# A change to a kernel

A Trainium2 kernel in raw Bass. Each change is traced through the code before it is run; then its result is given, and at the end why.

## The inputs

From the reference program:

~~~python
D_MODEL = 1024
BATCH = 1
SEQ = 128
DEPTH = 2
DEC_BATCH = 1
DEC_SEQ = 256
PAST_LEN = 128
GRID_W = 64
N_EVEN = (DEPTH + 1) // 2
N_ODD = DEPTH // 2
D_A = D_MODEL // 2
D_B = D_MODEL - D_A
A_HEADS = 4
A_DK = D_A // A_HEADS
A_DV = D_A // A_HEADS
B_HEADS = 8
B_DH = D_B // B_HEADS
NA_ROWS = 8
NA_COLS = 16
CHUNK = 32
Q_BLOCK = 128
CONV_W = 3
D_FF = ((8 * D_MODEL // 3 + 127) // 128) * 128
N_MOD = 9
AB_IN = 5 * D_A + 3 * D_B
EPS = 1e-6
LB_MAX = 1.0 - 1e-4
kernel_name = "hybrid_hgrn2_natten_shortconv_diffusion_step"
_drawn_inputs = setup_inputs
def setup_inputs(seed: int = 0) -> dict:
    key = jax.random.key(seed)
    ks = jax.random.split(key, 24)
    D = D_MODEL
    def nrm(k, shape, s):
        return jax.random.normal(k, shape, jnp.float32) * s
    return {
        'x_prompt': nrm(ks[0], (BATCH, SEQ, D), 1.0),
        'x_sample': nrm(ks[1], (DEC_BATCH, DEC_SEQ, D), 1.0),
        'c': nrm(ks[2], (DEC_BATCH, D), 1.0),
        'state_hgrn': nrm(ks[3], (DEC_BATCH, N_EVEN, 2, A_HEADS, A_DK, A_DV), 0.5),
        'cache_k': nrm(ks[4], (DEC_BATCH, N_EVEN, B_HEADS, PAST_LEN, B_DH), 1.0),
        'cache_v': nrm(ks[5], (DEC_BATCH, N_EVEN, B_HEADS, PAST_LEN, B_DH), 1.0),
        'c_ctx': nrm(ks[6], (D,), 1.0),
        'mod_w': nrm(ks[7], (DEPTH, D, N_MOD * D), D ** -0.5),
        'mod_b': nrm(ks[8], (DEPTH, N_MOD * D), 0.02),
        'norm_pre': 1.0 + nrm(ks[9], (DEPTH, 3, D), 0.02),
        'norm_post': 1.0 + nrm(ks[10], (DEPTH, 3, D), 0.02),
        'ffn_w_in': nrm(ks[11], (DEPTH, 2, D, 2 * D_FF), D ** -0.5),
        'ffn_w_out': nrm(ks[12], (DEPTH, 2, D_FF, D), D_FF ** -0.5),
        'ab_w_in': nrm(ks[13], (N_EVEN, D, AB_IN), D ** -0.5),
        'ab_w_out': nrm(ks[14], (N_EVEN, D_A + D_B, D), (D_A + D_B) ** -0.5),
        'a_lb': nrm(ks[15], (N_EVEN, 2, D_A), 1.0),
        'a_gnorm': 1.0 + nrm(ks[16], (N_EVEN, A_DV), 0.02),
        'b_rpb': nrm(ks[17], (N_EVEN, B_HEADS, 2 * NA_ROWS - 1, 2 * NA_COLS - 1), 0.1),
        'cv_w_in': nrm(ks[18], (N_ODD, D, 3 * D), D ** -0.5),
        'cv_conv': nrm(ks[19], (N_ODD, CONV_W, D), CONV_W ** -0.5),
        'cv_w_out': nrm(ks[20], (N_ODD, D, D), D ** -0.5),
    }
def setup_inputs(seed=0):
    import zlib
    import numpy as np
    out = dict(_drawn_inputs(seed))
    spreads = {}
    factors = {'norm_post': 2.95, 'a_gnorm': 4.979, 'b_rpb': 5.025}
    for name, (base, spread) in spreads.items():
        noise = np.random.default_rng([zlib.crc32(name.encode()), seed]).standard_normal(out[name].shape)
        drawn = base * np.exp(spread * noise) if base else spread * noise
        out[name] = __import__('jax').numpy.asarray(drawn.astype(out[name].dtype))
    for name, factor in factors.items():
        out[name] = (out[name] * factor).astype(out[name].dtype)
    return out
~~~

## The kernel

This version passes the check below. Parts that the changes do not touch are left out, as marked.

~~~python
from contextlib import ExitStack
import numpy as np
import concourse.bass as bass
from concourse import mybir
P = 128
D_MODEL, SEQ, DEC_SEQ, DEPTH = 1024, 128, 256, 2
NT = SEQ + DEC_SEQ
GROUPS = ((0, SEQ), (SEQ, NT))
KD = D_MODEL // P
D_FF = 2816
KF = D_FF // P
D_A = D_MODEL // 2
# ... lines 13 to 16 left out
TOKS = NT // P
# ... lines 18 to 36 left out
SUBLAYERS = (("ffn", 0), ("even", 0), ("ffn", 1), ("ffn", 2), ("odd", 0), ("ffn", 3))
# ... lines 38 to 75 left out
    return np.eye(P, dtype=np.float32), masks, window[order]
# ... lines 77 to 87 left out
        elif s in SUMMED:
# ... lines 89 to 109 left out
def plan():
    stages, freed, place, split, mod, summed = {}, [], {}, 0, 0, 0
    for st, n in ring_order():
        if st not in stages:
            stages[st] = dict(m=split, q=mod)
        place[st, n] = len(freed)
        if st in SUMMED.values():
# ... lines 117 to 124 left out
    for st in stages:
        stages[st]["n"] = sum(1 for at in place if at[0] == st)
    return stages, freed, place
def trunk(nc, x_prompt, x_sample, c, state_hgrn, cache_k, cache_v, c_ctx, mod_w, mod_b, norm_pre, norm_post,
# ... lines 129 to 131 left out
    stages, freed, place = plan()
    ctx = ExitStack()
    with ctx:
        def sb(name, shape, dt=F32):
            return ctx.enter_context(nc.sbuf_tensor(name, shape, dt))
        def sem(name):
            return ctx.enter_context(nc.semaphore(name))
        X = sb("X", [P, KD, NT])
# ... lines 140 to 142 left out
        TT = sb("TT", [P, 4, NT])
# ... lines 144 to 149 left out
        IDENT = sb("IDENT", [P, P])
# ... lines 151 to 158 left out
        CA = sb("CA", [P, 6, KD, 2])
        CC = sb("CC", [P, 6, KD, 2])
        LBT = sb("LBT", [P, 4, 8])
        SMALL = sb("SMALL", [P, 3, 4])
        STAT = sb("STAT", [P, 8, TOKS])
        EPSC = sb("EPSC", [P, 16])[:, 0:1]
# ... lines 165 to 194 left out
        BQ, BK, BV = mix(0, 4, NT), mix(W15, 4, NT), mix(2 * W15, TOKS, 512)
# ... lines 196 to 199 left out
        STRIP = [ROWS[:, 0:STRIP_W], TT[:, 3, 0:STRIP_W]]
# ... lines 201 to 203 left out
        VT = mix(AT0 + 5 * W15, TOKS, 512)
        CKR = TT[:, :, :].rearrange("p a b -> p (a b)")[:, 0:512]
# ... lines 206 to 209 left out
        OUTM = mix(AT0 + 2 * W15, KD, NT)
        KS = G.rearrange("p h n -> p (h n)").rearrange("p (u t) -> p u t", u=UNITS)
        KJ = TT[:, :, :].rearrange("p a b -> p (a b)")
        KTOK = TT[:, :, :].rearrange("p a b -> p (a b)")[:, 0:1024].rearrange("p (h j t) -> p h j t", h=2, j=4)
        KOUT = SQ[:, :, :].rearrange("p a b -> p (a b)")[:, 0:512]
        CB, CG = mix(0, KD, PADDED), mix(KD * PADDED, KD, PADDED)
        U = mix(2 * KD * PADDED, 2, PADDED)
        Y = mix((2 * KD + 2) * PADDED, PADDED)
        OUTC = mix((2 * KD + 3) * PADDED + 1, KD, NT)
        XS = mix(0, TOKS, D_MODEL)
        XSQ = mix(TOKS * D_MODEL, TOKS, D_MODEL)
# ... lines 221 to 227 stand in the diff
        half_ready = sem("half_ready")
        half_used = sem("half_used")
# ... lines 230 to 233 left out
        mod_step, mod_reduced, mod_folded = sem("mod_step"), sem("mod_reduced"), sem("mod_folded")
        coef_ready = sem("coef_ready")
# ... lines 236 to 242 stand in the diff
        const_set, fold_set = sem("const_set"), sem("fold_set")
        x_set = sem("x_set")
        x_summed = sem("x_summed")
# ... lines 246 to 252 left out
        h_scaled = sem("h_scaled")
        h_full = sem("h_full")
        h_hi = sem("h_hi")
        h_ready = sem("h_ready")
# ... lines 257 to 312 left out
        def split_act(e, st, jj, nk, i=0):
            yield_b = []
            p, uses = ring_at(st, jj)
            for b in range(2):
                def half(b=b, H=2 * stages[st]["m"] + half_of(st, jj, b)):
                    if b == 0:
                        e.wait_ge(raw_landed[p], (i + uses + 1) * 16)
                    e.wait_ge(half_used, i * 12 + (H + 1))
                    e.activation(WH[:, H % 4, 0:nk, :], RAW[:, p, 0:nk, b * P:(b + 1) * P],
                                 ACT.Copy).then_inc(half_hi, 1)
                yield_b.append(half)
            return yield_b
        def split_dve(e, st, jj, nk, i=0):
            out = []
            p, _ = ring_at(st, jj)
            for b in range(2):
                def half(b=b, H=2 * stages[st]["m"] + half_of(st, jj, b)):
                    k = H % 4
                    e.wait_ge(half_hi, i * 12 + (H + 1))
                    e.tensor_tensor(WL[:, k, 0:nk, :], RAW[:, p, 0:nk, b * P:(b + 1) * P],
                                    WH[:, k, 0:nk, :].bitcast(F32), ALU.subtract).then_inc(half_ready, 1)
                out.append(half)
            return out
# ... lines 336 to 350 left out
        def pe_half(e, st, jj, xh, xl, nk, out, first, last, i=0, steps=None):
            H = 2 * stages[st]["m"] + jj
            e.wait_ge(half_ready, i * 12 + (H + 1))
# ... lines 354 to 360 left out
        def pe_four(e, st, outs, order, high_ready, ready, tail):
            H = 2 * stages[st]["m"]
            kh = [(H + b) % 4 for b in range(4)]
            for kk in order[:len(order) - tail]:
# ... lines 365 to 370 left out
                for b in range(4):
                    if first:
                        e.wait_ge(half_ready, H + b + 1)
# ... lines 374 to 389 left out
        def cols3(t):
            return t[:, 0:NT]
# ... lines 392 to 397 stand in the diff
            t = SUMS if q < SUMMED_IN else PARTS
            return t[:, 512 * (q % 2):512 * (q % 2) + 512].rearrange("p (c n) -> p c n", c=2)
# ... lines 400 to 415 left out
        def attention_proj(step):
            part = 4 * (step % 2)
            if any(step in (at, at + 1) for at in SIGMOIDS):
                return 12 + step // 2 + step % 2, range(KD)
# ... lines 420 to 439 left out
        def _(sp):
            def load(st, jj, src, nk, i=0):
                p, _ = ring_at(st, jj)
                return sp.dma_start(RAW[:, p, 0:nk, :], src).then_inc(raw_landed[p], 16)
            def wait_ring(g):
                if g >= RING:
                    kind, count = freed[g - RING]
                    if kind == "split":
                        sp.wait_ge(half_ready, count)
                    elif kind == "sum":
# ... lines 450 to 455 stand in the diff
            for n in range(2 * TOKS):
                b, t = divmod(n, TOKS)
                half = slice(b * 512, (b + 1) * 512)
                sp.wait_ge(y_ready, n + 1)
                sp.dma_start([y_prompt[0][:, half], y_sample[0, 0:P, half], y_sample[0, P:2 * P, half]][t],
                             rows_of(n)).then_inc(y_stored, 16)
            sp.wait_ge(y_stored, 32 * TOKS)
        @block.gpsimd
        def _(pool):
            pool.memset(ONES[:], 1.0)
# ... lines 466 to 480 stand in the diff
            pool.wait_ge(masks_landed, 16 * 2)
            pool.wait_ge(h_ready, 16)
# ... lines 483 to 510 left out
                at = slice(BLK * j, BLK * j + BLK)
                pool.tensor_copy(ATT[at, :, at], ATTD[at]).then_inc(att_near, 1)
            for s in range(2, 6):
# ... lines 514 to 520 stand in the diff
                    (PAR_CONV, cv_conv.rearrange("o w (t p) -> (o w t) p", p=P)),
                    (PAR_LB, a_lb.rearrange("o w (t p) -> (o w t) p", p=P)),
                    (PAR_GN, a_gnorm),
# ... lines 524 to 526 left out
            for r0, src in rows:
                done, n = 0, src.shape[0]
                while done < n:
                    tile, at = divmod(r0 + done, P)
                    k = min(n - done, P - at)
                    act.dma_start(PS[at:at + k, tile, :], src[done:done + k, :]).then_inc(setup_landed, 16)
# ... lines 533 to 541 stand in the diff
                           ACT.Silu).then_inc(cond_ready, 1)
            act.wait_ge(lb_step, 1)
# ... lines 544 to 559 left out
            def root(src, at, when):
                act.wait_ge(*when)
                act.activation(STAT[:, at, :], src, ACT.Sqrt, bias=EPSC[:, 0:1],
# ... lines 563 to 568 left out
            def open_cols_out(n):
                act.wait_ge(open_turned, n + 1)
                act.activation(MOD[:, 0:16, :].rearrange("p (c t) g -> p c t g", c=2)[:, :, 2 * n:2 * n + 2, :],
# ... lines 572 to 580 stand in the diff
                        if d:
# ... lines 582 to 599 stand in the diff
                B = bank[4 + d % 4]
                o2, y2 = (ACC[:], RSTD[:]) if d == 0 else (SQ[:, d % 2, :], TT[:, 2 + d % 2, :])
# ... lines 602 to 605 left out
                act.activation(o2, cols3(B), ACT.Square).then_inc(out_sq, 1)
# ... lines 607 to 612 left out
                for g, (t0, t1) in enumerate(GROUPS):
                    a = act.activation(y2[:, t0:t1], B[:, t0:t1], ACT.Square, scale=CC[:, s, d, g:g + 1])
                a.then_inc(out_sqy, 1)
            def tile_scaled(s, OUT, d):
                for g, (t0, t1) in enumerate(GROUPS):
                    a = act.activation(OUT[:, d, t0:t1], bank[4 + d % 4][:, t0:t1], ACT.Copy,
# ... lines 619 to 626 left out
            def turnover(s, OUT, n):
                st = f"out{s}"
                nxt = ahead(act, split_act, s, "out", n)
# ... lines 630 to 633 left out
                if s == 5:
# ... lines 635 to 639 left out
                    for at in range(2, 2 * TOKS):
# ... lines 641 to 648 left out
            def ffn(s):
                f, st = SUBLAYERS[s][1], f"in{s}"
                def pair(i, j):
# ... lines 652 to 654 left out
                    for b in range(2):
# ... lines 656 to 658 left out
                        act.activation(TT[:, b, :], cols3(bank[b]), ACT.Silu).then_inc(silu_done, 1)
# ... lines 660 to 684 left out
            def even(s):
                def proj(tau):
# ... lines 687 to 703 left out
                    if part == 4:
                        act.wait_ge(half_used, used(f"in{s}", tau // 2, tau % 2))
                        act.wait_ge(diag_mm, 3)
                        act.activation(G[:, q, :], cols3(B), ACT.Silu).then_inc(proj_out, 1)
# ... lines 708 to 720 left out
                    act.activation({0: QF, 1: FF, 2: FB}[part][:, q, :], cols3(B), ACT.Copy).then_inc(proj_out, 1)
# ... lines 722 to 749 left out
                for step in range(24 + 3):
# ... lines 751 to 762 left out
                    if u < 24:
                        act.wait_ge(s_max, 2 * u + 2)
                        n = NT if head_block(u)[1] else P
                        act.activation(TT[:, u % 3, 0:n], score_bank(u)[:, 0:n], ACT.Exp,
                                       bias=SMALL[:, 0, u % 4:u % 4 + 1], scale=DH ** -0.5,
                                       accum_out=SMALL[:, 1, u % 4:u % 4 + 1]).then_inc(s_exp, 1)
# ... lines 769 to 821 left out
                for h in range(HEADS_A):
# ... lines 823 to 831 left out
                    act.activation(SQ[:, h % 2, :], cols3(bank[h]), ACT.Square).then_inc(o_sq, 1)
                    act.activation(FF[:, h, :], cols3(bank[h]), ACT.Copy).then_inc(o_copied, 1)
# ... lines 834 to 842 left out
                for n in range(3):
                    for b in range(2):
                        ahead(act, split_act, s, "out", n)[b]()
                        out_tile(s, OUTM, f"out{s}", n, b, 2 * n + b)
                turnover(s, OUTM, 3)
            def odd(s):
                for tau in range(24):
                    if tau % 2 == 0:
                        for half in ahead(act, split_act, s, "in", tau // 2):
                            half()
                    d = tau % 8
                    if tau < 16:
                        act.wait_ge(half_used, used(f"in{s}", tau // 2, tau % 2))
                        dst = (CB if tau < 8 else CG)[:, d, :]
                        for g, (t0, t1) in enumerate(GROUPS):
                            a = act.activation(dst[:, t0 + 1 + g:t1 + 1 + g], bank[tau % 4][:, t0:t1], ACT.Copy)
# ... lines 859 to 863 left out
                for d in range(KD):
# ... lines 865 to 867 left out
                    for g, (t0, t1) in enumerate(GROUPS):
                        a = act.activation(HH[:, d, t0:t1], CG[:, d, t0 + 1 + g:t1 + 1 + g], ACT.Copy)
                    a.then_inc(cat_hi, 1)
                for n in range(3):
                    for b in range(2):
# ... lines 873 to 888 stand in the diff
            for s in range(6):
                {"ffn": ffn, "even": even, "odd": odd}[SUBLAYERS[s][0]](s)
        @block.vector
# ... lines 892 to 900 stand in the diff
            dve.tensor_tensor(LBT[:, 1, :], lb_in, lb_in, ALU.subtract).then_inc(lb_step, 1)
            dve.wait_ge(lb_step, 2)
            dve.reciprocal(LBT[:, 1, :], LBT[:, 0, :]).then_inc(lb_step, 1)
            dve.wait_ge(lb_step, 3)
            dve.tensor_tensor(LBT[:, 2, :], LBT[:, 0, :], LBT[:, 1, :], ALU.mult).then_inc(lb_step, 1)
            dve.wait_ge(lb_step, 4)
            dve.tensor_tensor(LBT[:, 3, :], LBT[:, 2, :], LBT[:, 2, :], ALU.subtract).then_inc(lb_step, 1)
            dve.wait_ge(lb_step, 5)
# ... lines 909 to 918 stand in the diff
                dve.tensor_tensor(m, m, PAR[:, 8 * g:8 * g + 8].rearrange("p (t g) -> p t g", g=1)
                                  .broadcast_to([P, 8, 2]), ALU.add).then_inc(coef_step, 1)
# ... lines 921 to 927 left out
                if part == 1:
                    c_ = dve.scalar_tensor_tensor(CA[:, b], m, 1.0, gain, ALU.add, ALU.mult)
                else:
                    c_ = dve.scalar_tensor_tensor(CC[:, b], m, HALF[b], gain, ALU.mult, ALU.mult)
                c_.then_inc(coef_ready, 1)
            def mod_sums(s, q, steps):
# ... lines 934 to 940 left out
                for kk in steps:
                    for g in range(2):
                        w, by = RAW[:, p, kk, :], COND[:, kk, g:g + 1]
                        if kk == 0:
                            x = dve.tensor_scalar(a[:, g, :], w, by, None, ALU.mult)
                        else:
                            dve.wait_ge(mod_step, 16 * n0 + 2 * kk + g - 1)
                            x = dve.scalar_tensor_tensor(a[:, g, :], w, by, a[:, g, :], ALU.mult, ALU.add)
                        x.then_inc(mod_step, 1)
                if steps[-1] == KD - 1:
# ... lines 951 to 953 left out
                    dve.tensor_reduce(RED[:, q, :], a.rearrange("p g (b i) -> p (g b) i", i=32), AX.X, ALU.add,
                                      apply_transpose=True).then_inc(mod_reduced, 1)
            def one_over(at, n):
# ... lines 957 to 978 stand in the diff
                dve.wait_ge(h_full, 8 * s + d + 1)
                dve.wait_ge(h_hi, 8 * s + d + 1)
                dve.tensor_tensor(HL[:, d, :], TT[:, 2 + d % 2, :], HH[:, d, :].bitcast(F32),
                                  ALU.subtract).then_inc(h_ready, 1)
            def add_terms(s, d, OUT):
                if d == 0 and s == 5:
                    return
                if d == 0:
# ... lines 987 to 989 left out
                    dve.tensor_tensor(ROOT[:], X[:, 0, :], OUT[:, 0, :], ALU.mult).then_inc(xy_done, 1)
                    dve.wait_ge(coef_ready, 3 * s + 3)
                    last = CC[:, s, 7, :].rearrange("p (g n) -> p g n", n=1).broadcast_to([P, 2, SUM_COLS])
                    dve.tensor_tensor(W7[:, :, 1, :], last, last, ALU.mult)
# ... lines 994 to 1001 left out
                dve.tensor_tensor(RSTD[:], RSTD[:], TT[:, 2 + d % 2, :], ALU.add).then_inc(y_added, 1)
                dve.wait_ge(out_done, 4 + 8 * s + d + 1)
                dve.wait_ge(xy_added, 6 * s + d - 1)
                dve.tensor_tensor(TT[:, 0, :], X[:, d, :], OUT[:, d, :], ALU.mult).then_inc(xy_done, 1)
                dve.wait_ge(xy_done, 8 * s + d + 1)
                dve.tensor_tensor(ROOT[:], ROOT[:], TT[:, 0, :], ALU.add).then_inc(xy_added, 1)
            def scaled_y(OUT, d):
                return OUT[:, d, :] if d else cols3(bank[3])
            def scale_y(s, OUT, d):
                dve.wait_ge(row_bcast, 2 * s + 2)
                dve.wait_ge(out_done, 4 + 8 * s + d + 1)
                dve.tensor_tensor(scaled_y(OUT, d), OUT[:, d, :], cols3(bank[4]), ALU.mult).then_inc(y_scaled, 1)
            def add_y(OUT, d, n):
                dve.wait_ge(y_scaled, n)
                dve.tensor_tensor(X[:, d, :], X[:, d, :], scaled_y(OUT, d), ALU.add).then_inc(x_new, 1)
            def turnover(s, OUT, n):
                if s not in SUMMED:
                    add_terms(s, 6, OUT)
                else:
                    split_dve(dve, f"in{s + 1}", 1, 8)[0]()
                if s < 5:
                    dve.wait_ge(out_sq, 8 * s + 8)
                    dve.tensor_tensor(TT[:, 1, :], X[:, 7, :], cols3(bank[7]), ALU.mult).then_inc(xy_done, 1)
                    if s not in SUMMED:
                        split_dve(dve, f"in{s + 1}", 1, 8)[0]()
                one_over(0, 2 * s + 2)
                if s == 5:
                    dve.wait_ge(rstd_done, 2 * s + 2)
                    for at in range(2 * TOKS):
                        dve.wait_ge(x_copied, at + 1)
                        dve.wait_ge(out_rows, at + 1)
                        dve.scalar_tensor_tensor(rows_of(at), bank[4 + at % 3][:], STAT[:, 1, at % TOKS:at % TOKS + 1],
                                                 rows_of(at), ALU.mult, ALU.add).then_inc(y_ready, 1)
                    return
                sum_y2, sum_xy = sum_out(bank[0], 1), sum_out(bank[1], 0)
                r, a, q = STAT[:, 1, :], STAT[:, 2, :], bank[2][:, 0:TOKS]
                dve.wait_ge(rstd_done, 2 * s + 2)
                dve.wait_ge(stat_done, 2 * s + 2)
                dve.tensor_tensor(a, sum_y2, r, ALU.mult).then_inc(sum_step, 1)
                dve.wait_ge(sum_step, 5 * s + 1)
                dve.scalar_tensor_tensor(q, sum_xy, 2.0, a, ALU.mult, ALU.add).then_inc(sum_step, 1)
                dve.wait_ge(sum_step, 5 * s + 2)
                dve.tensor_tensor(q, q, r, ALU.mult).then_inc(sum_step, 1)
                dve.wait_ge(sum_step, 5 * s + 3)
                dve.tensor_tensor(q, q, STAT[:, 4, :], ALU.add).then_inc(sum_step, 1)
                dve.wait_ge(sum_step, 5 * s + 4)
                dve.tensor_scalar(STAT[:, 4, :], q, 0.0, None, ALU.max).then_inc(sum_step, 1)
# ... lines 1049 to 1052 left out
                if s - 1 in SUMMED:
                    dve.wait_ge(mod_reduced, summed_before(s))
# ... lines 1055 to 1066 stand in the diff
                f, st = SUBLAYERS[s][1], f"in{s}"
                def pair(i, j):
                    nxt = [split_dve(dve, st, j + 2 + q, 8, i) for q in range(2)] if j < 20 else \
                        [split_dve(dve, f"out{s}", q, 8) for q in range(2)]
# ... lines 1071 to 1076 left out
                    for b in range(2):
# ... lines 1078 to 1082 left out
                        dve.tensor_tensor(TT[:, 2 + b, :], TT[:, b, :], cols3(bank[2 + b]),
                                          ALU.mult).then_inc(gated, 1)
                    for b in range(2):
                        dve.wait_ge(act_hi, i * 6 + (base + b + 1))
                        at = bass.ds(i * 6 + (j + b), 1)
                        dve.tensor_tensor(AL[:, at, :], TT[:, 2 + b:3 + b, :], AH[:, at, :].bitcast(F32),
# ... lines 1089 to 1095 left out
                for n in range(11):
                    nxt = ahead(dve, split_dve, s, "out", n)
# ... lines 1098 to 1104 left out
                    if q < summed_slots(s):
                        mod_sums(s, q, range(KD))
# ... lines 1107 to 1110 left out
            def even(s):
# ... lines 1112 to 1155 left out
                for step in range(24 + 1):
                    u = step
                    if u < 24:
# ... lines 1159 to 1171 left out
                        dve.tensor_scalar(top, top, DH ** -0.5, None, ALU.mult).then_inc(s_max, 1)
                    u = step - 1
                    if 0 <= u < 24:
# ... lines 1175 to 1178 left out
                        dve.tensor_scalar(TT[:, u % 3, 0:n], TT[:, u % 3, 0:n], SMALL[:, 2, u % 4:u % 4 + 1], None,
                                          ALU.mult).then_inc(p_ready, 1)
# ... lines 1181 to 1199 left out
                for j in range(3):
                    dve.tensor_tensor(flat(QB, j), flat(QF, j), flat(FB, j), ALU.mult).then_inc(qb_done, 1)
                for j in range(3):
                    dve.wait_ge(diag_mm, j + 1)
                    dve.wait_ge(qb_done, j + 1)
                    dve.tensor_tensor(flat(QF, j), flat(QF, j), flat(FF, j), ALU.mult).then_inc(q_gated, 1)
# ... lines 1206 to 1209 left out
                def totals(lv, j):
# ... lines 1211 to 1214 left out
                    dve.tensor_tensor(left, left, right, ALU.mult).then_inc(lvl_t, 1)
                for lv in range(LEVELS):
                    b = 1 << lv
                    for j in range(3):
# ... lines 1219 to 1224 left out
                        dve.tensor_tensor(k, k, two_totals(FF, FB, 512 * j, 256 // b, b, b, 0, b),
                                          ALU.mult).then_inc(lvl_k, 1)
                    for j in range(3):
                        dve.wait_ge(lvl_mm, 3 * lv + j + 1)
                        q = two_halves(QB, QF, 512 * j, 256 // b, b)
                        dve.tensor_tensor(q, q, two_totals(FB, FF, 512 * j, 256 // b, b, b, 0, b),
                                          ALU.mult).then_inc(lvl_q, 1)
# ... lines 1232 to 1261 left out
                for h in range(HEADS_A):
# ... lines 1263 to 1267 left out
                    dve.tensor_tensor(FF[:, h, :], FF[:, h, :], RSTD[:], ALU.mult).then_inc(o_step, 1)
                    dve.wait_ge(o_step, 3 * h + 2)
                    dve.scalar_tensor_tensor(FF[:, h, :], FF[:, h, :], PAR[:, PAR_GN:PAR_GN + 1], G[:, h, :],
                                             ALU.mult, ALU.mult).then_inc(o_step, 1)
                head_lo(HEADS_A - 1)
                dve.wait_ge(half_ready, 2 * stages[f"out{s}"]["m"] + 4)
# ... lines 1274 to 1278 left out
            def odd(s):
# ... lines 1280 to 1291 left out
                for tau in range(24):
# ... lines 1293 to 1319 left out
                    dve.tensor_scalar(y, U[:, d % 2, 1:1 + n], taps[1], None, ALU.mult).then_inc(conv_step, 1)
                    for q, w in enumerate((0, 2)):
                        dve.wait_ge(conv_step, 4 * d + 2 + q)
                        dve.scalar_tensor_tensor(y, U[:, d % 2, w:w + n], taps[w], y, ALU.mult,
# ... lines 1324 to 1326 left out
                    dve.tensor_tensor(CG[:, d, 1:1 + n], y, CB[:, d, 1:1 + n], ALU.mult).then_inc(conv_done, 1)
                for d in range(5, KD):
                    conv_lo(d)
                for n in range(3):
                    for b in range(2):
                        ahead(dve, split_dve, s, "out", n)[b]()
# ... lines 1333 to 1335 left out
            for d in range(2):
                dve.wait_ge(x_set, d + 1)
                dve.wait_ge(row_bcast, 1)
                scaled(0, d)
            def open_coefficients(n):
# ... lines 1341 to 1348 left out
                dve.scalar_tensor_tensor(CA[:, 0, 2 * n:2 * n + 2, :], m[:, 1], 1.0, gain, ALU.add,
                                         ALU.mult).then_inc(open_ready, 1)
            dve.sem_inc(coef_step, 2)
            dve.sem_inc(coef_ready, 2)
            dve.wait_ge(x_set, KD)
            for d in range(KD):
                if d % 2 == 0:
# ... lines 1356 to 1376 stand in the diff
                (p0, uses0), (p1, uses1) = ring_at(st, n), ring_at(st, n + 1)
                if q == 0 and steps[0] == 0:
# ... lines 1379 to 1385 left out
                for kk in steps:
                    for strip in range(4):
                        half = slice((strip % 2) * P, (strip % 2) * P + P)
                        mm = pe.matmul(bank[MOD_BANK[g]][32 * strip:32 * strip + 32, at:at + P], COND[:, kk, :],
                                       RAW[:, (p0, p1)[strip // 2], kk, half], start=(kk == 0), stop=(kk == KD - 1))
                if steps[-1] == KD - 1:
                    mm.then_inc(mod_used, 2)
            def mod_four(st, steps):
                g = first_group(st)
                slots = [ring_at(st, n) for n in range(4)]
                if steps[0] == 0:
                    for earlier in range(g - 1, -1, -1):
                        if MOD_BANK.get(earlier) == MOD_BANK[g]:
                            pe.wait_ge(mod_cols, earlier + 1)
                            break
                    for p, uses in slots:
                        pe.wait_ge(raw_landed[p], 16 * (uses + 1))
                for kk in steps:
                    for strip in range(4):
                        mm = pe.matmul(bank[MOD_BANK[g]][32 * strip:32 * strip + 32, 0:256], COND[:, kk, :],
                                       RAW[:, slots[strip][0], kk, :], start=(kk == 0), stop=(kk == KD - 1))
                if steps[-1] == KD - 1:
                    mm.then_inc(mod_used, 4)
            def open_piece(n):
# ... lines 1410 to 1414 left out
                for kk in range(KD):
                    for strip in range(4):
                        half = slice((strip % 2) * P, (strip % 2) * P + P)
                        mm = pe.matmul(bank[OPEN_BANK[n]][32 * strip:32 * strip + 32, 0:P], COND[:, kk, :],
                                       RAW[:, (p0, p1)[strip // 2], kk, half], start=(kk == 0), stop=(kk == KD - 1))
# ... lines 1420 to 1435 left out
            def fold(s, k):
# ... lines 1437 to 1444 left out
                else:
                    pe.wait_ge(gated, 2 + 22 * SUBLAYERS[s][1] + 22)
# ... lines 1447 to 1463 left out
            def first_four(s):
                steps = pe_four(pe, f"in{s}", [cols3(bank[b]) for b in range(4)], range(KD),
                                lambda kk: pe.wait_ge(h_hi, 8 * s + kk + 1),
                                lambda kk: pe.wait_ge(h_ready, 8 * s + kk + 1), 1)
# ... lines 1468 to 1494 left out
            def last_turnover(s):
# ... lines 1496 to 1498 left out
                for n in range(TOKS):
                    turned(X, n, 1, x_rows)
# ... lines 1501 to 1505 left out
                for n in range(TOKS):
                    turned(OUTF, n, 4, out_rows)
                for n in range(TOKS, 2 * TOKS):
                    pe.wait_ge(x_copied, n - 2)
                    turned(X, n, 1, x_rows)
                    if n == TOKS:
# ... lines 1512 to 1514 left out
            def turnover(s):
# ... lines 1516 to 1522 left out
                mod_four(st, range(1))
                pe.wait_ge(out_sq, 8 * s + 8)
                sums(bank[0], SQ[:, 1, :], lambda t: W7[:, group(t), :, :].rearrange("p k n -> p (k n)"),
                     lambda t: slice(2 * t * SUM_COLS, 2 * (t + 1) * SUM_COLS), closes=True).then_inc(stat_done, 1)
                mod_four(st, range(1, 2))
# ... lines 1528 to 1539 stand in the diff
                    base = 22 * f + j
                    if j == 0:
                        pe.wait_ge(silu_done, base + 2)
# ... lines 1543 to 1545 left out
                    for b in range(2):
                        pe.wait_ge(silu_done, i * 6 + (base + b + 1))
                        pe_half(pe, st, 2 * j + b, hh, hl, 8, cols3(bank[b]), True, True, i)
                        if s and j == 2 and b == 0:
                            mod_turn(between(s))
                    for b in range(2):
                        pe.wait_ge(gated, i * 6 + (base + b + 1))
                        pe_half(pe, st, 2 * j + 2 + b, hh, hl, 8, cols3(bank[2 + b]), True, True, i)
# ... lines 1554 to 1557 left out
                def half(i, h):
                    j, b = slot_of(st, h)
                    r, t = j % 3, (2 * (j // 3) + b) % 4
                    if r == 0:
                        pe.wait_ge(out_done, i * 4 + (8 * s + 2 * (j // 3) + b + 1))
                    if b == 0:
                        pe.wait_ge(act_ready, 2 + 22 * f + min(8 * r + 8, KF))
                    if j == 3 and b == 1 and s in SUMMED:
                        pe.wait_ge(mod_cols, first_group(SUMMED[s]) + 2)
                    if h == 23 and s in SUMMED:
                        early_sums(s)
                    pe_half(pe, st, h, lambda kk: AH[:, 8 * r + kk, :], lambda kk: AL[:, 8 * r + kk, :], out_nk(st, j),
                            cols3(bank[4 + t]), r == 0, r == 2, i)
                    if b == 0 and s in SUMMED and j in FOLD_OUT and 4 * FOLD_OUT[j] < summed_slots(s):
                        fold(s, FOLD_OUT[j])
                if s in SUMMED:
                    for h in range(24):
                        half(0, h)
                    pe.wait_ge(mod_cols, between(s + 1))
                else:
                    with pe.Fori(0, 2) as i:
                        for h in range(12):
                            half(i, h)
# ... lines 1581 to 1590 left out
            def even(s):
                def proj(tau, steps=None):
# ... lines 1593 to 1610 left out
                    H = 2 * (stages[f"in{s}"]["m"] + j)
                    k = H % 4
                    pe.wait_ge(half_ready, H + 2)
# ... lines 1614 to 1768 left out
                def head_stat(h):
                    pe.wait_ge(o_copied, h + 1)
                    pe.matmul(cols3(bank[h]), ONES[:], SQ[:, h % 2, :], start=True, stop=True).then_inc(o_stat, 1)
# ... lines 1772 to 1801 left out
            def odd(s):
                first_four(s)
                for tau in range(4, 24):
                    if tau >= 20:
                        pe.wait_ge(conv_step, 4 * (tau - 20) + 1)
                    elif tau >= 4:
                        pe.wait_ge(proj_out, 32 + tau - 3)
                    pe_half(pe, f"in{s}", tau, hh, hl, 8, cols3(bank[tau % 4]), True, True)
                    if tau == 4:
                        mod_turn(between(s))
                for _ in out_four(s, range(KD), lambda kk: pe.wait_ge(cat_ready, 8 + kk + 1)):
                    pass
                out_small(s)
                turnover(s)
            pe.sem_inc(silu_done, 2)
# ... lines 1817 to 1829 stand in the diff
            pe.sem_inc(mod_turned, 2)
            for s in range(6):
                {"ffn": ffn, "even": even, "odd": odd}[SUBLAYERS[s][0]](s)
_INS = ['x_prompt', 'x_sample', 'c', 'state_hgrn', 'cache_k', 'cache_v', 'c_ctx', 'mod_w', 'mod_b', 'norm_pre',
# ... lines 1834 to 1836 left out
def kernel(**inputs):
# ... lines 1838 to 1842 left out
    given |= dict(zip(("identity", "level_masks", "window_mask", "flip_scaled"), constants()))
# ... lines 1844 to 1851 left out
~~~

## The check

Each version is built for the chip and then run in the instruction-level simulator with its race detector on. The run must end, and the outputs must be finite and agree with the reference within bounds. A version can fail by a data race, a semaphore race, a deadlock, NaN or inf, wrong values, a read of memory that it has not written, or a refusal by the build. The simulator fills memory that was never written with NaN and refuses most reads of bytes that still belong to an earlier tile.

## Change 1, to the kernel above

~~~diff
--- before.py
+++ after.py
@@ -221,7 +221,7 @@
         PS = TT[:, 0:1, :].rearrange("p a (t n) -> p (a t) n", t=3)
         bank = [ctx.enter_context(nc.psum_tensor(f"bank{i}", [P, 512], F32)) for i in range(8)]
         raw_landed = [sem(f"raw_landed{i}") for i in range(RING)]
-        setup_landed = sem("setup_landed")
+        ident_landed, setup_landed = sem("ident_landed"), sem("setup_landed")
         x_landed = sem("x_landed")
         masks_landed = sem("masks_landed")
         half_hi = sem("half_hi")
@@ -236,7 +236,7 @@
         open_rows, open_turned, open_cols, open_biased, open_ready = (
             sem(n) for n in ("open_rows", "open_turned", "open_cols", "open_biased", "open_ready"))
         coef_step = sem("coef_step")
-        tp_done = sem("tp_done")
+        tp_done, x_turned = sem("tp_done"), sem("x_turned")
         par_ready = sem("par_ready")
         cond_ready = sem("cond_ready")
         lb_step = sem("lb_step")
@@ -392,6 +392,8 @@
         def rows_of(n):
             b, t = divmod(n, TOKS)
             return XS[:, t, b * 512:(b + 1) * 512]
+        def h_home(s, d):
+            return TT[:, d % 2 if s == 0 else d // 7, :] if s == 0 or d % 2 == 0 or d == 7 else cols3(bank[7])
         def sum_out(B, k):
             return B[:, 0:6 * SUM_COLS].rearrange("p (t k n) -> p t k n", t=TOKS, k=2)[:, :, k, 0]
         def partial(s, q):
@@ -450,6 +452,9 @@
                         sp.wait_ge(mod_step, 16 * count)
                     else:
                         sp.wait_ge(mod_used, count)
+            xr = [x_prompt[0], x_sample[0, 0:P], x_sample[0, P:2 * P]]
+            for t in range(TOKS):
+                sp.dma_start(XS[:, t, :], xr[t]).then_inc(x_landed, 16)
             for st, n in ring_order():
                 wait_ring(place[st, n])
                 load(st, n, *src_of(st, n))
@@ -466,15 +471,10 @@
             pool.memset(COND[:], 0.0)
             pool.memset(W7[:], 1.0)
             pool.memset(EPSC[:], EPS).then_inc(const_set, 1)
-            def first_splits(st):
-                pool.wait_ge(half_ready, 2 * stages[st]["m"])
-                for n in range(2):
-                    for half in split_dve(pool, st, n, 8):
-                        half()
             def half_low(st):
                 pool.wait_ge(half_ready, 2 * stages[st]["m"] + 3)
                 split_dve(pool, st, 1, 8)[1]()
-            first_splits("in0")
+            pool.wait_ge(h_ready, 8)
             pool.dma_start(LMASK, level_masks).then_inc(masks_landed, 16)
             pool.dma_start(WINDOW[:], window_mask).then_inc(masks_landed, 16)
             half_low("in1")
@@ -514,7 +514,7 @@
                 half_low(f"in{s}")
         @block.scalar
         def _(act):
-            act.dma_start(IDENT[:], identity).then_inc(setup_landed, 16)
+            act.dma_start(IDENT[:], identity).then_inc(ident_landed, 16)
             rows = [(PAR_MOD, mod_b.rearrange("l (t p) -> (l t) p", p=P)),
                     (PAR_PRE, norm_pre.rearrange("l j (t p) -> (l j t) p", p=P)),
                     (PAR_POST, norm_post.rearrange("l j (t p) -> (l j t) p", p=P)),
@@ -533,9 +533,10 @@
                     done += k
                     n_par += 1
             assert n_par == 10, n_par
-            xr = [x_prompt[0], x_sample[0, 0:P], x_sample[0, P:2 * P]]
             for t in range(TOKS):
-                act.dma_start(XS[:, t, :], xr[t]).then_inc(x_landed, 16)
+                act.wait_ge(x_landed, 16 * TOKS)
+                act.activation(XSQ[:, t, :], XS[:, t, :], ACT.Square,
+                               accum_out=STAT[:, 4, t:t + 1]).then_inc(x_summed, 1)
             act.wait_ge(par_ready, 1)
             act.wait_ge(const_set, 1)
             act.activation(COND[:, :, 0:2], PAR[:, PAR_COND:PAR_COND + 16].rearrange("p (g k) -> p k g", g=2),
@@ -572,9 +573,11 @@
                                bank[OPEN_BANK[n]][:, 0:8].rearrange("p (c t g) -> p c t g", c=2, t=2),
                                ACT.Copy).then_inc(open_cols, 1)
             def h_source(s, d):
-                return cols3(bank[7]) if s else TT[:, d % 2, :]
+                return h_home(s, d)
             def high_parts(s):
                 if s:
+                    if SUBLAYERS[s][0] == "ffn":
+                        act.activation(STAT[:, 7, 0:1], EPSC[:], ACT.Silu)
                     act.wait_ge(coef_ready, 3 * s + 2)
                 for d in range(KD):
                     if s == 0 and d % 2 == 0:
@@ -582,18 +585,21 @@
                             open_rows_out(d // 2)
                             open_cols_out(d // 2)
                         act.wait_ge(open_ready, d // 2 + 1)
+                    if s == 0 and d < 2:
+                        for half in split_act(act, "in0", d, 8):
+                            half()
                     act.wait_ge(h_scaled, 8 * s + d + 1)
                     for g, (t0, t1) in enumerate(GROUPS):
                         a = act.activation(HH[:, d, t0:t1], h_source(s, d)[:, t0:t1], ACT.Identity,
                                            bias=MOD[:, 24 * s + d, g:g + 1], scale=CA[:, s, d, g:g + 1])
                     a.then_inc(h_hi, 1)
-                    if s:
+                    if s and d in range(1, 7):
                         act.wait_ge(h_ready, 8 * s + d - 1)
                         for g, (t0, t1) in enumerate(GROUPS):
                             a = act.activation(TT[:, 2 + d % 2, t0:t1], h_source(s, d)[:, t0:t1], ACT.Identity,
                                                bias=MOD[:, 24 * s + d, g:g + 1], scale=CA[:, s, d, g:g + 1])
                         a.then_inc(h_full, 1)
-                    if SUBLAYERS[s][0] == "ffn" and d == (3 if s else 7):
+                    if s == 0 and d == 7:
                         act.activation(STAT[:, 7, 0:1], EPSC[:], ACT.Silu)
             def tile_squares(s, st, n, b, d):
                 act.wait_ge(half_used, used(st, n, b))
@@ -873,16 +879,9 @@
                         ahead(act, split_act, s, "out", n)[b]()
                         out_tile(s, OUTC, f"out{s}", n, b, 2 * n + b)
                 turnover(s, OUTC, 3)
-            for t in range(TOKS):
-                act.wait_ge(x_landed, 16 * TOKS)
-                act.activation(XSQ[:, t, :], XS[:, t, :], ACT.Square,
-                               accum_out=STAT[:, 4, t:t + 1]).then_inc(x_summed, 1)
             root(STAT[:, 4, :], 5, (x_summed, TOKS))
             open_rows_out(0)
             open_cols_out(0)
-            for n in range(2):
-                for half in split_act(act, "in0", n, 8):
-                    half()
             act.sem_inc(mod_rows, 2)
             act.sem_inc(mod_cols, 2)
             high_parts(0)
@@ -892,9 +891,15 @@
         def _(dve):
             dve.sem_inc(gated, 2)
             dve.sem_inc(act_ready, 2)
+            def x_tiles(d0, d1):
+                for d in range(d0, d1):
+                    dve.wait_ge(x_turned, d + 1)
+                    dve.tensor_copy(X[:, d, :], cols3(bank[1 + d % 4])).then_inc(x_set, 1)
+            x_tiles(0, 4)
             dve.wait_ge(tp_done, 1)
             dve.tensor_copy(PAR[:, 0:PAR_ROWS], bank[0][:, 0:PAR_ROWS]).then_inc(par_ready, 1)
-            dve.wait_ge(setup_landed, 16 * 11)
+            x_tiles(4, KD)
+            dve.wait_ge(ident_landed, 16)
             dve.tensor_reduce(FOLD[:], IDENT[:].rearrange("p (q r) -> p r q", r=32), AX.X, ALU.add).then_inc(fold_set, 1)
             lb_in = PAR[:, PAR_LB:PAR_LB + 8]
             dve.wait_ge(par_ready, 1)
@@ -909,10 +914,6 @@
             dve.tensor_scalar(LBT[:, 2, :], LBT[:, 3, :], 0.0, LB_MAX, ALU.max, ALU.min).then_inc(lb_step, 1)
             dve.wait_ge(lb_step, 6)
             dve.tensor_scalar(LBT[:, 3, :], LBT[:, 2, :], -1.0, 1.0, ALU.mult, ALU.add).then_inc(lb_step, 1)
-            dve.wait_ge(cond_ready, 1)
-            for d in range(KD):
-                dve.wait_ge(tp_done, 2 + d)
-                dve.tensor_copy(X[:, d, :], cols3(bank[1 + d % 4])).then_inc(x_set, 1)
             def coefficients(g):
                 m = MOD[:, 8 * g:8 * g + 8, :]
                 dve.wait_ge(mod_cols, g + 1)
@@ -957,22 +958,18 @@
                 dve.wait_ge(root_done, n)
                 dve.reciprocal(STAT[:, at + 1, :], STAT[:, at, :]).then_inc(rstd_done, 1)
             def scaled(s, d):
-                if s and d == 0:
+                if s and d == 1:
                     dve.wait_ge(out_done, 4 + 8 * s)
-                elif s:
-                    dve.wait_ge(h_hi, 8 * s + d)
-                    dve.wait_ge(h_full, 8 * s + d)
-                elif d >= 2:
-                    dve.wait_ge(h_hi, d - 1)
-                    dve.wait_ge(h_full, d - 1)
-                dve.tensor_tensor(cols3(bank[7]) if s else TT[:, d % 2, :], X[:, d, :], cols3(bank[5]),
-                                  ALU.mult).then_inc(h_scaled, 1)
+                if d >= 2:
+                    dve.wait_ge(h_hi, 8 * s + d - 1)
+                    dve.wait_ge(h_full, 8 * s + d - 1)
+                dve.tensor_tensor(h_home(s, d), X[:, d, :], cols3(bank[5]), ALU.mult).then_inc(h_scaled, 1)
             def full(s, d):
                 dve.wait_ge(h_scaled, 8 * s + d + 1)
                 if d >= 2:
                     dve.wait_ge(h_ready, 8 * s + d - 1)
                 for g, (t0, t1) in enumerate(GROUPS):
-                    x = dve.tensor_scalar(TT[:, 2 + d % 2, t0:t1], TT[:, d % 2, t0:t1], CA[:, s, d, g:g + 1],
+                    x = dve.tensor_scalar(TT[:, 2 + d % 2, t0:t1], h_home(s, d)[:, t0:t1], CA[:, s, d, g:g + 1],
                                           MOD[:, 24 * s + d, g:g + 1], ALU.mult, ALU.add)
                 x.then_inc(h_full, 1)
             def low(s, d):
@@ -1055,12 +1052,14 @@
                 dve.wait_ge(row_bcast, 2 * s + 1)
                 dve.wait_ge(x_new, 8 * (s - 1) + 1)
                 scaled(s, 0)
+                full(s, 0)
                 for d in range(1, KD):
                     scale_y(s - 1, OUT, d)
                     add_y(OUT, d, 8 * (s - 1) + d + 1)
                     dve.wait_ge(x_new, 8 * (s - 1) + d + 1)
                     scaled(s, d)
                     low(s, d - 1)
+                full(s, KD - 1)
                 low(s, KD - 1)
                 dve.wait_ge(half_ready, 2 * stages[f"in{s}"]["m"] + 4)
             def ffn(s):
@@ -1356,21 +1355,34 @@
                     open_coefficients(d // 2)
                     dve.wait_ge(open_ready, d // 2 + 1)
                 full(0, d)
+                if d < 2:
+                    for half in split_dve(dve, "in0", d, 8):
+                        half()
                 if 1 <= d < KD - 1:
                     scaled(0, d + 1)
                 low(0, d)
-            dve.wait_ge(half_ready, 4)
             for s in range(6):
                 {"ffn": ffn, "even": even, "odd": odd}[SUBLAYERS[s][0]](s)
         @block.tensor
         def _(pe):
             pe.sem_inc(half_used, 4)
             pe.wait_ge(const_set, 1)
-            pe.wait_ge(setup_landed, 16 * 11)
+            pe.wait_ge(ident_landed, 16)
+            pe.wait_ge(x_landed, 16 * TOKS)
+            def x_turn(d0, d1):
+                for d in range(d0, d1):
+                    if d >= 4:
+                        pe.wait_ge(x_set, d - 3)
+                    for t in range(TOKS):
+                        mm = pe.transpose(bank[1 + d % 4][:, t * P:(t + 1) * P], XS[:, t, d * P:(d + 1) * P], IDENT[:])
+                    mm.then_inc(x_turned, 1)
+            x_turn(0, 4)
+            pe.wait_ge(setup_landed, 16 * 10)
             for t in range(3):
                 n = min(P, PAR_ROWS - t * P)
                 mm = pe.transpose(bank[0][:, t * P:t * P + n], PS[0:n, t, :], IDENT[0:n, 0:n])
             mm.then_inc(tp_done, 1)
+            x_turn(4, KD)
             def mod_pair(st, n, steps=range(KD)):
                 k = 4 * first_group(st) + n
                 g, q = divmod(k, 4)
@@ -1528,12 +1540,13 @@
                 pe.wait_ge(xy_done, 8 * s + 8)
                 sums(bank[1], TT[:, 1, :], lambda t: CC[:, s, 7, group(t):group(t) + 1].broadcast_to([P, SUM_COLS]),
                      lambda t: sum_at(t, 0), closes=True).then_inc(stat_done, 1)
-                mod_four(st, range(2, 5))
+                mod_four(st, range(2, 3))
                 pe.wait_ge(rstd_done, 2 * s + 2)
                 spread(bank[4], 1)
+                mod_four(st, range(3, 4))
                 pe.wait_ge(rstd_done, 2 * s + 3)
                 spread(bank[5], 6)
-                mod_four(st, range(5, KD))
+                mod_four(st, range(4, KD))
             def ffn(s):
                 f, st = SUBLAYERS[s][1], f"in{s}"
                 def pair(i, j):
@@ -1817,13 +1830,6 @@
             pe.sem_inc(out_done, 4)
             pe.wait_ge(cond_ready, 1)
             open_piece(0)
-            pe.wait_ge(x_landed, 16 * TOKS)
-            for d in range(KD):
-                if d >= 4:
-                    pe.wait_ge(x_set, d - 3)
-                for t in range(TOKS):
-                    mm = pe.transpose(bank[1 + d % 4][:, t * P:(t + 1) * P], XS[:, t, d * P:(d + 1) * P], IDENT[:])
-                mm.then_inc(tp_done, 1)
             pe.wait_ge(rstd_done, 1)
             spread(bank[5], 6)
             open_turn(0)
~~~

### Trace

1. Hunks in order.
   - `ident_landed` is split from `setup_landed`; `x_turned` is split from `tp_done`.
   - `h_home(s, d)` is new. For s=0 it is TT[d%2]. Otherwise d=0,2,4,6 give TT0, d=7 gives TT1, and d=1,3,5 give bank 7.
   - SP loads XS before the ring loads.
   - Pool drops `first_splits` and waits `h_ready` 8 before the mask DMAs.
   - ACT counts IDENT on `ident_landed`, squares XS early into XSQ and STAT[4], and for s>0 loads Silu at the start of ffn `high_parts`. It splits in0 inside `high_parts(0)` and writes TT[2+d%2] itself only for d=1..6 when s>0.
   - DVE copies X in two parts around PAR, runs `full(s,0)` and `full(s,7)`, and splits in0.
   - PE transposes X first, in banks 1-4, and regroups the `mod_four` steps.

2. Counts of the split semaphores. IDENT gives 16 on `ident_landed`, waited at 16 by PE and DVE. The parameter rows give ten DMAs (`assert n_par == 10`), waited at `16 * 10`. `x_landed` receives three DMAs and is waited at 48 by PE and ACT. Every wait is at the full count, which is the only value the Trainium skill's DMA page accepts as landed.

3. Can the new prologue cycle? PE needs const, IDENT and XS, then `x_turn(0,4)` fills banks 1,2,3,4 and raises `x_turned` to 4. DVE `x_tiles(0,4)` raises `x_set` to 4, then waits `tp_done` 1. PE meanwhile needs only the ten DMAs, already issued by ACT ahead of its waits. `x_turn(4,8)`: d=4 rewrites bank 1 after `x_set` 1, and d=7 rewrites bank 4 after `x_set` 4. DVE's second part waits `x_turned` 5..8. No edge points backwards, and no bank is rewritten before its copy is done.

4. Does bank 0 or a later piece collide? PE waits `cond_ready` 1 before `open_piece(0)`. ACT raises it after `par_ready`, so bank 0 has been copied. The OPEN_BANK values are left out. Before the change `open_piece(0)` preceded the X transposes into banks 1-4; now it follows them. If OPEN_BANK[0] were one of those banks, the old order would have overwritten the piece unless it had already been read, and nothing printed makes the transposes wait for that read. Afterwards PE waits `rstd_done` 1, from a reciprocal that DVE issues after all the X copies. The dropped DVE wait on `cond_ready` guarded no printed X operand.

5. The early squares. ACT waits 48, writes XSQ, which lies past XS in the mix space, and raises `x_summed` to 3. `root(STAT[:, 4, :], 5, (x_summed, TOKS))` still waits for that. EPSC is first needed in `root`, after `act.wait_ge(const_set, 1)`. LMASK's address is not printed, but its load now follows `h_ready` 8, by which time XS and XSQ have been consumed.

6. The in0 splits.
   - ACT at d=0 passes `open_ready` 1, does halves 0 and 1 (`half_used` is pre-raised to 4) giving `half_hi` 2, then `h_hi` 1.
   - DVE at d=0 does `full(0,0)`, waits `half_hi` 1 and 2, subtracts to `half_ready` 2, then `low(0,0)`.
   - At d=1 ACT splits to `half_hi` 4 before `h_hi` 2. DVE does `full(0,1)`, reaches `half_ready` 4, then `scaled(0,2)`, which needs `h_hi` 1 and `h_full` 1, both present.

   Could a ring load for in0 wait on something now behind the split? The old ACT code made these splits before all of `high_parts(0)`, and the old DVE stopped at `low(0,0)` without `h_hi` 1. So the load depended on nothing later then, and ACT now stops there no earlier.

   The dropped `dve.wait_ge(half_ready, 4)` separated Pool's increments from DVE's. All four now come from DVE in order.

7. Tile homes for s>0. `scaled(s,0)` writes TT0, whose previous user is the add in `add_terms`, an earlier DVE instruction. `scaled(s,1)` writes bank 7 after `out_done` 4+8s, the ACT read of the last output tile. `scaled(s,2)` rewrites TT0 after `h_hi` and `h_full` reach 8s+1. `scaled(s,3)` rewrites bank 7 after both reach 8s+2, so ACT's two reads of d=1 are over. `scaled(s,6)` needs 8s+5, covering d=4. `scaled(s,7)` writes TT1, earlier read by PE in `sums(bank[1], TT[:, 1, :], ...)`; the `row_bcast` wait comes from PE's later spread. Each reuse distance is covered.

8. `h_full` now has two incrementers. Can a wait be met by the wrong one? ACT's first increment, at d=1, follows `h_scaled` 8s+2, which DVE issues after `full(s,0)`. The queue is strict FIFO by the Trainium skill's PSUM page, so 8s+1 belongs to `full(s,0)`. ACT's d=6 gives 8s+7, and `low(s,6)` waits for it before DVE reaches `full(s,7)`, which gives 8s+8. The order is fixed throughout.

9. TT2 and TT3. `full(s,0)` writes TT2 after the DVE add that read it. ACT d=1 writes TT3 with `h_ready` ≥ 8s; ACT d=2 writes TT2 after 8s+1, when `low(s,0)` has read it. `full(s,7)` writes TT3 after `h_ready` 8s+6, that is after `low(s,5)`. Both `full` and `low` read settled values: `full` waits `h_scaled`, `low` waits `h_full` and `h_hi`.

10. Does `full(s,0)` read CA and MOD too soon, with no `coef_ready` wait? ACT needs `coef_ready` 3s+2 before `h_hi`. The old `scaled(s,1)` waited for that `h_hi`, so DVE must have issued those coefficients before `scaled(s,0)`; the printed loop holds none. `full` then waits for `scaled(s,0)`'s own completion, later in the same FIFO. That closes the read after write.

11. Who takes TT0 and TT1 next? In ffn, ACT's Silu writes TT1 after a matmul that needs `h_ready` 8s+8, hence after `full(s,7)`. In the even sublayer CKR lies over TT0 and part of TT1, which were formerly idle at this time. Pool's printed wait `pool.wait_ge(h_ready, 16)` precedes its work there; the CKR load itself is left out. That is the one reuse not fully visible.

12. Operands. `scaled` has one PSUM input (bank 5) and an SBUF output; `full` reads SBUF only. Pool touches no PSUM. The `mod_four` steps 0, 1, 2, 3, 4..7 still cover 0..7, with start only at kk=0 and the increment at kk=7. The early Silu writes only STAT[7,0], scratch in every printed line.

13. Weighing: no fault was followed to the end. The riskiest new access is the `h_home` use of TT0 and TT1 with the mixed `h_full` count. It is closed by the `h_hi` and `h_full` waits at `8 * s + d - 1` and the `row_bcast` wait, together with DVE's order. The residual doubt is the unseen CKR load and OPEN_BANK. The forecast is a pass.

Verdict before the run: it passes the check (chance of passing: 85 in 100).

### Result

The version passed the check. It also gave the right result on a Trainium2 chip.

## Why change 1 passed

A near version deadlocked:

~~~text
DeadlockException: Deadlock detected!
simulate(): machine quiescent with 43 timeline(s) still parked — deadlock:
  core 0 I-3105: parked on SemWait { wait: SyncWait { sync_type: semaphore, id: 110, ant_name: Some("half_hi"), wait_mode: sem_ge_imm, wait_value: Some(1), wait_reg: None }, receive_overhead_ns: 7 }
  core 0 I-557: parked on SemWait { wait: SyncWait { sync_type: semaphore, id: 146, ant_name: Some("h_ready"), wait_mode: sem_ge_imm, wait_value: Some(8), wait_reg: None }, receive_overhead_ns: 8 }
[cut]
~~~

From that version to this one:

~~~diff
--- before.py
+++ after.py
@@ -586,4 +586,7 @@
                             open_cols_out(d // 2)
                         act.wait_ge(open_ready, d // 2 + 1)
+                    if s == 0 and d < 2:
+                        for half in split_act(act, "in0", d, 8):
+                            half()
                     act.wait_ge(h_scaled, 8 * s + d + 1)
                     for g, (t0, t1) in enumerate(GROUPS):
~~~

The place most easily broken is the moved in0 split. The change deletes the old `split_act(act, "in0", n, 8)` loop before `high_parts(0)`, drops Pool's `first_splits("in0")`, and lets DVE run `split_dve(dve, "in0", d, 8)` between `full(0, d)` and `low(0, d)`. Each DVE half waits `e.wait_ge(half_hi, i * 12 + (H + 1))`, and the printed source of those increments is ACT.

The lines `if s == 0 and d < 2:` with `split_act(act, "in0", d, 8)` supply them: `half_hi` reaches 2 at d=0 and 4 at d=1. At each `d` they stand before ACT's `h_scaled` wait of that `d`; at d=0 they follow `act.wait_ge(open_ready, d // 2 + 1)`, which DVE's `open_coefficients(0)` meets before `full(0, 0)`. Their own waits are for the landed ring piece and `half_used` 1 to 4, covered by `pe.sem_inc(half_used, 4)`.

The near version lacks exactly those lines. The message shows an instruction parked on `half_hi` value 1, likely DVE's first half. DVE then never reaches `low(0, 0)`, so `h_ready` stays at 0, and the other parked instruction, `h_ready` value 8, is likely Pool's `pool.wait_ge(h_ready, 8)`. The message names no engines.

The rule comes from the code and the message: a counted wait needs its increment issued, and on a path that does not depend on the waiter. The near version fails the first part, since it has no in0 split on ACT there at all. This version also gave the right result on the chip.

The trace in hindsight. The forecast was right. Step 6 decided it: it gives ACT's halves as `half_hi` 2 and then 4, ahead of DVE's subtracts. Those increments are what the near version lacks.

Step 12 is false in "an SBUF output": for s>0 and d=1, 3, 5, `h_home` returns `cols3(bank[7])`, so `scaled` writes PSUM there. The operand stays legal, with one PSUM input, bank 5.

Steps 4, 10 and 11 rest partly on left-out lines: the OPEN_BANK values, where the coefficients are issued, and the CKR load. The pass shows that none of these failed in the run.

To carry over. When a producer and consumer pair of counted steps moves to new places in two engine queues, check that every awaited increment is still issued, and that its issuer waits for nothing the consumer does later.
